# A change to a kernel

A Trainium2 kernel in Tile. Each change is traced through the code before it is run; then its result is given, and at the end why.

## The reference

~~~python
import math
import jax, jax.numpy as jnp
from jax import lax
import numpy as np
D_MODEL = 1024
BATCH = 1
SEQ = 512
DEPTH = 2
GRID_W = 64
NA_HEADS = 8
NA_HEAD_DIM = 64
NA_WIDTH = NA_HEADS * NA_HEAD_DIM
NA_WIN_R = 8
NA_WIN_C = 16
DA_HEADS = 4
DA_HEAD_DIM = 64
DA_V_DIM = 2 * DA_HEAD_DIM
DA_WIDTH = DA_HEADS * DA_V_DIM
MIX_WIDTH = NA_WIDTH + DA_WIDTH
IN_COLS = 4 * NA_WIDTH + 4 * DA_WIDTH
Q_BLOCK = 128
T5_BUCKETS = 32
T5_MAX_EXACT = 8
T5_MAX_DIST = 128
NORM_EPS = 1e-6
SUBLN_EPS = 1e-5
kernel_name = "hybrid_natten_diffattn_encoder"
def rmsnorm(x, g, eps=NORM_EPS):
    xf = x.astype(jnp.float32)
    y = xf * lax.rsqrt(jnp.mean(xf * xf, axis=-1, keepdims=True) + eps)
    return (y * g.astype(jnp.float32)).astype(x.dtype)
def t5_bucket(rel):
    n = T5_BUCKETS // 2
    ret = jnp.where(rel > 0, n, 0)
    a = jnp.abs(rel)
    small = a < T5_MAX_EXACT
    af = jnp.maximum(a, 1).astype(jnp.float32)
    large = T5_MAX_EXACT + (jnp.log(af / T5_MAX_EXACT) / math.log(T5_MAX_DIST / T5_MAX_EXACT)
                            * (n - T5_MAX_EXACT)).astype(jnp.int32)
    large = jnp.minimum(large, n - 1)
    return ret + jnp.where(small, a, large)
def neighborhood_attention(q, k, v, rpb):
    b, s, h, dh = q.shape
    rows = s // GRID_W
    wr = min(NA_WIN_R, rows)
    scale = dh ** -0.5
    def to_grid(t):
        return t.reshape(b, rows, GRID_W, h, dh).transpose(0, 3, 1, 2, 4)
    qg, kg, vg = to_grid(q), to_grid(k), to_grid(v)
    c = jnp.arange(GRID_W)
    cs = jnp.clip(c - NA_WIN_C // 2, 0, GRID_W - NA_WIN_C)
    col_idx = cs[:, None] + jnp.arange(NA_WIN_C)[None, :]
    col_bias_idx = col_idx - c[:, None] + (NA_WIN_C - 1)
    def row_step(r):
        rs = jnp.clip(r - wr // 2, 0, rows - wr)
        qr = lax.dynamic_index_in_dim(qg, r, axis=2, keepdims=False)
        kr = lax.dynamic_slice_in_dim(kg, rs, wr, axis=2)[:, :, :, col_idx]
        vr = lax.dynamic_slice_in_dim(vg, rs, wr, axis=2)[:, :, :, col_idx]
        row_bias_idx = rs + jnp.arange(wr) - r + (NA_WIN_R - 1)
        bias = rpb[:, row_bias_idx][:, :, col_bias_idx]
        bias = bias.transpose(0, 2, 1, 3).astype(jnp.float32)
        logits = jnp.einsum('bhcd,bhicjd->bhcij', qr, kr).astype(jnp.float32) * scale + bias[None]
        p = jax.nn.softmax(logits.reshape(b, h, GRID_W, wr * NA_WIN_C), axis=-1)
        p = p.reshape(b, h, GRID_W, wr, NA_WIN_C).astype(vr.dtype)
        return jnp.einsum('bhcij,bhicjd->bhcd', p, vr)
    out = lax.map(row_step, jnp.arange(rows))
    return out.transpose(1, 0, 3, 2, 4).reshape(b, s, h * dh)
def diff_attention(q, k, v, t5_table, lam, lam_init, subln_g):
    b, s, h, _, dh = q.shape
    nb = s // Q_BLOCK
    scale = dh ** -0.5
    qb = q.reshape(b, nb, Q_BLOCK, h, 2, dh).transpose(1, 0, 2, 3, 4, 5)
    kpos = jnp.arange(s)
    def block_step(args):
        qblk, i = args
        qpos = i * Q_BLOCK + jnp.arange(Q_BLOCK)
        bias = t5_table[t5_bucket(kpos[None, :] - qpos[:, None])]
        bias = bias.transpose(2, 0, 1).astype(jnp.float32)
        logits = jnp.einsum('bqhtd,bkhtd->bhtqk', qblk, k).astype(jnp.float32) * scale
        p = jax.nn.softmax(logits + bias[None, :, None], axis=-1)
        attn = (p[:, :, 0] - lam * p[:, :, 1]).astype(v.dtype)
        return jnp.einsum('bhqk,bkhe->bqhe', attn, v)
    out = lax.map(block_step, (qb, jnp.arange(nb)))
    out = out.transpose(1, 0, 2, 3, 4).reshape(b, s, h, DA_V_DIM)
    out = rmsnorm(out, subln_g, eps=SUBLN_EPS) * (1.0 - lam_init)
    return out.reshape(b, s, h * DA_V_DIM)
def setup_inputs(seed: int = 0) -> dict:
    key = jax.random.key(seed)
    ks = jax.random.split(key, 12)
    f32 = jnp.float32
    x = jax.random.normal(ks[0], (BATCH, SEQ, D_MODEL), f32)
    norm_g = 1.0 + 0.01 * jax.random.normal(ks[1], (DEPTH, D_MODEL), f32)
    w_in = jax.random.normal(ks[2], (DEPTH, D_MODEL, IN_COLS), f32) * D_MODEL ** -0.5
    na_rpb = 0.1 * jax.random.normal(ks[3], (DEPTH, NA_HEADS, 2 * NA_WIN_R - 1, 2 * NA_WIN_C - 1), f32)
    lambda_q1 = 0.1 * jax.random.normal(ks[4], (DEPTH, DA_HEAD_DIM), f32)
    lambda_k1 = 0.1 * jax.random.normal(ks[5], (DEPTH, DA_HEAD_DIM), f32)
    lambda_q2 = 0.1 * jax.random.normal(ks[6], (DEPTH, DA_HEAD_DIM), f32)
    lambda_k2 = 0.1 * jax.random.normal(ks[7], (DEPTH, DA_HEAD_DIM), f32)
    subln_g = 1.0 + 0.01 * jax.random.normal(ks[8], (DEPTH, DA_V_DIM), f32)
    t5_table = 0.1 * jax.random.normal(ks[9], (T5_BUCKETS, DA_HEADS), f32)
    w_out = jax.random.normal(ks[10], (DEPTH, MIX_WIDTH, D_MODEL), f32) * MIX_WIDTH ** -0.5
    final_g = 1.0 + 0.01 * jax.random.normal(ks[11], (D_MODEL,), f32)
    return {"x": x, "norm_g": norm_g, "w_in": w_in, "na_rpb": na_rpb,
            "lambda_q1": lambda_q1, "lambda_k1": lambda_k1,
            "lambda_q2": lambda_q2, "lambda_k2": lambda_k2,
            "subln_g": subln_g, "t5_table": t5_table,
            "w_out": w_out, "final_g": final_g}
def reference(x, norm_g, w_in, na_rpb, lambda_q1, lambda_k1, lambda_q2, lambda_k2,
              subln_g, t5_table, w_out, final_g):
    b, s, _ = x.shape
    A = NA_WIDTH
    o_b = 4 * NA_WIDTH
    Bw = DA_WIDTH
    for l in range(DEPTH):
        h = rmsnorm(x, norm_g[l])
        proj = h @ w_in[l]
        q_a = proj[..., 0:A].reshape(b, s, NA_HEADS, NA_HEAD_DIM)
        k_a = proj[..., A:2 * A].reshape(b, s, NA_HEADS, NA_HEAD_DIM)
        v_a = proj[..., 2 * A:3 * A].reshape(b, s, NA_HEADS, NA_HEAD_DIM)
        g_a = proj[..., 3 * A:4 * A]
        out_a = neighborhood_attention(q_a, k_a, v_a, na_rpb[l])
        q_b = proj[..., o_b:o_b + Bw].reshape(b, s, DA_HEADS, 2, DA_HEAD_DIM)
        k_b = proj[..., o_b + Bw:o_b + 2 * Bw].reshape(b, s, DA_HEADS, 2, DA_HEAD_DIM)
        v_b = proj[..., o_b + 2 * Bw:o_b + 3 * Bw].reshape(b, s, DA_HEADS, DA_V_DIM)
        g_b = proj[..., o_b + 3 * Bw:o_b + 4 * Bw]
        lam_init = 0.8 - 0.6 * math.exp(-0.3 * l)
        lam = (jnp.exp(jnp.sum(lambda_q1[l].astype(jnp.float32) * lambda_k1[l].astype(jnp.float32)))
               - jnp.exp(jnp.sum(lambda_q2[l].astype(jnp.float32) * lambda_k2[l].astype(jnp.float32)))
               + lam_init)
        out_b = diff_attention(q_b, k_b, v_b, t5_table, lam, lam_init, subln_g[l])
        y = jnp.concatenate([out_a * jax.nn.silu(g_a), out_b * jax.nn.silu(g_b)], axis=-1)
        x = x + y @ w_out[l]
    return rmsnorm(x, final_g)
_drawn_inputs = setup_inputs
def setup_inputs(seed=0):
    import zlib
    import numpy as np
    out = dict(_drawn_inputs(seed))
    spreads = {}
    factors = {'norm_g': 5.848, 'na_rpb': 7.171, 'lambda_q1': 2.965, 'subln_g': 8.0, 'final_g': 5.654}
    for name, (base, spread) in spreads.items():
        noise = np.random.default_rng([zlib.crc32(name.encode()), seed]).standard_normal(out[name].shape)
        drawn = base * np.exp(spread * noise) if base else spread * noise
        out[name] = __import__('jax').numpy.asarray(drawn.astype(out[name].dtype))
    for name, factor in factors.items():
        out[name] = (out[name] * factor).astype(out[name].dtype)
    return out
~~~

## The kernel

This version passes the check below. Parts that the changes do not touch are left out, as marked.

~~~python
import math
from contextlib import ExitStack
import concourse.bass as bass
import concourse.tile as tile
from concourse import mybir
from concourse.masks import make_identity
from concourse._compat import with_exitstack
F32 = mybir.dt.float32
F32R = mybir.dt.float32r
AF = mybir.ActivationFunctionType
ALU = mybir.AluOpType
PSUM = bass.MemoryType.PSUM
DRAM = bass.MemoryType.DRAM
P = 128
S = 512
D = 1024
DEPTH = 2
KC = D // P
ROWS = 8
GW = 64
NB = 4
# ... lines 22 to 36 stand in the diff
def _view(t, off, dims):
    return bass.AP(tensor=t.tensor, offset=t.offset + off, ap=[list(t.ap[0])] + [list(d) for d in dims])
@with_exitstack
def hybrid_encoder(ctx: ExitStack, tc: tile.TileContext, x, norm_g, w_in, na_rpb,
                   lambda_q1, lambda_k1, lambda_q2, lambda_k2,
                   subln_g, t5_table, w_out, final_g, out):
    nc = tc.nc
    const = ctx.enter_context(tc.tile_pool(name="const", bufs=1))
    big = ctx.enter_context(tc.tile_pool(name="big", bufs=2))
    wp = ctx.enter_context(tc.tile_pool(name="wp", bufs=2))
    qk = ctx.enter_context(tc.tile_pool(name="qk", bufs=2))
    w4 = ctx.enter_context(tc.tile_pool(name="w4", bufs=W4_BUFS))
    ypool = ctx.enter_context(tc.tile_pool(name="ypool", bufs=4))
    work = ctx.enter_context(tc.tile_pool(name="work", bufs=2))
    small = ctx.enter_context(tc.tile_pool(name="small", bufs=6))
    dram = ctx.enter_context(tc.tile_pool(name="dram", bufs=1, space=DRAM))
    ps_p = ctx.enter_context(tc.tile_pool(name="ps_p", bufs=3, space=PSUM))
    ps_s = ctx.enter_context(tc.tile_pool(name="ps_s", bufs=2, space=PSUM))
    ps_t = ctx.enter_context(tc.tile_pool(name="ps_t", bufs=2, space=PSUM))
    ps_v = ctx.enter_context(tc.tile_pool(name="ps_v", bufs=1, space=PSUM))
    V, A, G, T = nc.vector, nc.scalar, nc.gpsimd, nc.tensor
    g_first = w4.tile([1, D], F32, name="g_row", tag="w4k")
    A.dma_start(out=g_first, in_=norm_g[0:1, :])
    ident = const.tile([P, P], F32, name="ident")
    make_identity(nc, ident)
    nhalf = const.tile([P, NB], F32, name="nhalf")
    G.memset(nhalf, -0.5)
    ones_r = const.tile([P, 2], F32R, name="ones_r")
    A.activation(out=ones_r, in_=nhalf[:, 0:2], func=AF.Copy, scale=-2.0)
    one_row = const.tile([1, P], F32, name="one_row")
    V.memset(one_row, 1.0)
    def load_raw(src, hf):
# ... lines 69 to 125 stand in the diff
        V.tensor_reduce(out=sm, in_=pr, axis=mybir.AxisListType.X, op=ALU.add)
        A.activation(out=sm, in_=sm, func=AF.Exp)
        lam_init = 0.8 - 0.6 * math.exp(-0.3 * l)
# ... lines 129 to 136 stand in the diff
        A.copy(out=oh, in_=ps)
        V.tensor_tensor(out=ol, in0=ps, in1=oh.bitcast(F32), op=ALU.subtract)
    def rstd(ss):
        rs = small.tile([P, 1], F32, name="rs")
        G.tensor_tensor(out=rs, in0=ss, in1=nhalf[:, 0:1], op=ALU.pow)
        return rs
    def norm_stat(xt):
        junk = w4.tile([P, D], F32, name="w4k")
        ss = small.tile([P, 1], F32, name="ss")
        A.activation(out=junk, in_=xt, func=AF.Square, scale=1.0 / 32, accum_out=ss)
        G.tensor_scalar_add(ss, ss, 1e-6)
        return junk, rstd(ss)
    def spread(row):
        gps = [ps_s.tile([P, S], F32, name="st") for _ in range(2)]
# ... lines 151 to 162 stand in the diff
                kc = 4 * hf + i
                T.transpose(out=pt[:, i, :], in_=xn[:, kc * P:(kc + 1) * P], identity=ident)
            ks = slice(4 * hf, 4 * hf + 4)
            split(pt, hTh[:, ks, c0:c0 + P], hTl[:, ks, c0:c0 + P])
# ... lines 167 to 173 stand in the diff
        n = 0
        for a, b in ((wh, hTh), (wh, hTl), (wl, hTh)):
            for kc in range(KC):
# ... lines 177 to 193 stand in the diff
            q = qk.tile([P, S], F32R, name="qs", bufs=QK_BUFS)
            src = pp[64 * m:64 * m + 64, :]
            A.activation(out=q[0:64], in_=src, func=AF.Copy, scale=0.125)
            V.scalar_tensor_tensor(out=q[64:128], in0=src, scalar=0.125, in1=q[0:64].bitcast(F32),
                                   op0=ALU.mult, op1=ALU.subtract)
            res.append(q)
        return res
    def evac_k(pp, natural):
        kt = qk.tile([P, 4, S], F32R, name="kt", bufs=2)
        for m in range(2):
            src = pp[64 * m:64 * m + 64, :]
            kh, kl = kt[0:64, m, :], kt[0:64, 2 + m, :]
            if natural:
                src = src.rearrange("p (b r c) -> p b r c", r=ROWS, c=C8)
# ... lines 208 to 214 stand in the diff
        A.activation(out=th, in_=pp, func=AF.Tanh, scale=0.5)
# ... lines 216 to 317 stand in the diff
        seq += [(w_out[l, i], i == 3) for i in range(4)]
    W = Weights(seq)
    def norm_gain(src):
        g = w4.tile([P, D], F32, name="g_bc", tag="w4k")
        nc.sync.dma_start(out=g, in_=src.broadcast_to([P, D]))
        return [g[:, 0:S], g[:, S:D]]
    xs_d = dram.tile([NB, P, D], F32, name="xs_d")
    def x_load(t):
        xi = ypool.tile([P, D], F32, name="y")
        nc.sync.dma_start(out=xi, in_=x[t])
        return xi
# ... lines 329 to 332 left out
    def pinned(start):
        last = {}
        for i in nc.cur_bb.bb.instructions[start:]:
            behind(i, last.get(i.engine))
            last[i.engine] = i.name
        return last
    def held(start, last):
        for i in nc.cur_bb.bb.instructions[start:]:
            behind(i, last.get(i.engine))
    mark = len(nc.cur_bb.bb.instructions)
    xt = [x_load(0)]
    raws = [load_raw(W.seq[0][0], 0)]
# ... lines 345 to 349 left out
        wm = ps_v.tile([P, S], F32, name="pv")
# ... lines 351 to 353 left out
    gps = spread(g_first)
    warm(WARM[1])
    kh = [hTh[:, i] for i in range(KC)]
    kl = [hTl[:, i] for i in range(KC)]
    w = [wp.tile([P, KC, 256], F32R, name=nm) for nm in ("wh", "wl")]
    lo, hi = slice(0, 4), slice(4, 8)
    def conv0(ks, r):
        A.copy(out=w[0][:, ks, :], in_=r)
        G.tensor_tensor(out=w[1][:, ks, :], in0=r, in1=w[0][:, ks, :].bitcast(F32), op=ALU.subtract)
    ns = [norm_stat(xt[0])]
    conv0(lo, raws[0])
    ns.append(norm_stat(xt[1]))
# ... lines 366 to 378 stand in the diff
                for kc in range(k0, k0 + 4):
                    T.matmul(out=pp[:, 0:256], lhsT=h[kc][:, 64 + t * P:64 + t * P + P], rhs=b[:, kc, :],
                             start=(first and h is kh and kc == 0), stop=(not first and kc == KC - 1))
    for t in range(NB):
        pp = ps_p.tile([P, S], F32, name="pp")
        vb0_part(pp, t, (kh, kl), w[0], True)
        if t + 1 < NB:
            norm_apply(t + 1, xt[t + 1], gps, *ns[t + 1])
# ... lines 387 to 475 stand in the diff
            A.activation(out=pp, in_=xt[t][:, cs], func=AF.Square, scale=1.0 / 32,
# ... lines 477 to 494 stand in the diff
                out_part(pp, t, half, ws[half])
            out_sum(pp, t, 1)
            ss = small.tile([P, 1], F32, name="ss")
            V.tensor_scalar(out=ss, in0=sst[:, t, 0:1], scalar1=sst[:, t, 1:2], scalar2=1e-6,
                            op0=ALU.add, op1=ALU.add)
            rs = rstd(ss)
            if last:
                A.activation(out=xn[t][:, 0:384], in_=xn[t][:, 0:384], func=AF.Copy, scale=rs)
                V.tensor_scalar_mul(xn[t][:, 384:D], xn[t][:, 384:D], rs)
# ... lines 504 to 511 stand in the diff
def _blocked(x):
    return x.reshape(8, 8, 8, 1024).transpose(1, 0, 2, 3).reshape(4, 128, 1024)
def _raster(y):
    return y.reshape(8, 8, 8, 1024).transpose(1, 0, 2, 3).reshape(1, 512, 1024)
def _halves(w):
    k = w.shape[0] // 256
    return w.reshape(2, k, 128, w.shape[1]).transpose(0, 2, 1, 3).reshape(2, 128, 1024)
def _pack_in(w):
    import numpy as np
    base = {"VB": 3072, "VA": 1024, "GB": 3584, "GA": 1536}
# ... lines 522 to 563 left out
    return a if per_layer is None else np.stack([per_layer(z) for z in a])
def kernel(**inputs):
# ... lines 566 to 572 left out
    for name in _INS:
        a = _np.ascontiguousarray(_layout(name, inputs[name]))
        arrays[f"in_{name}_dram"] = a
        args.append(nc.dram_tensor(f"in_{name}_dram", a.shape, _mybir.dt.from_np(a.dtype), kind="ExternalInput").ap())
    for i, (shape, dtype) in enumerate(_OUTS):
        dt = _mybir.dt.from_np(_np.dtype(dtype))
        args.append(nc.dram_tensor(f"out_{i}_dram", shape, dt, kind="ExternalOutput").ap())
# ... lines 580 to 583 left out
~~~

## The check

Each version is built for the chip and then run in the instruction-level simulator with its race detector on. The run must end, and the outputs must be finite and agree with the reference within bounds. A version can fail by a data race, a semaphore race, a deadlock, NaN or inf, wrong values, a read of memory that it has not written, or a refusal by the build. The simulator fills memory that was never written with NaN and refuses most reads of bytes that still belong to an earlier tile. Tile gives a tile its slot at its first write; tiles of one tag take their slots in the order in which the code first writes them, while other ready work may be reordered; a deadlock over slots is found when the kernel is built.

## Change 1, to the kernel above

~~~diff
--- before.py
+++ after.py
@@ -22,15 +22,16 @@
 C8 = 8
 HW = S + 64
 NEG_BIG = 1e30
-W4_BUFS = 10
+W4_BUFS = 6
 WARM = (7, 2)
 WRAW_BUFS = 2
 QK_BUFS = 4
-ORDER = ("VB0", "QB0", "AB0", "QB1", "VB1", "AB1", "QB2", "GB0", "AB2", "QB3", "VA0", "AB3", "QA0", "GB1",
-         "AA0", "QA1", "VA1", "AA1", "QA2", "AA2", "QA3", "GA0", "AA3", "GA1")
+ORDER = ("VB0", "QB0", "QB1", "VB1", "QB2", "GB0", "QB3", "VA0", "QA0", "GB1",
+         "QA1", "VA1", "QA2", "QA3", "GA0", "GA1")
+FILL_B = 5400
+FILL_A = 7800
 A_TILES = ((0, 1), (1, 1), (2, 1), (0, 3))
-A_SLOT = ((0, 0, 256), (1, 1, 128), (2, 1, 128), (0, 1, 768))
-A_PV = ((1, 0, 128), (3, 256, 128), (0, 0, 384), (2, 128, 128))
+A_PV = ((1, 128, 128, 0, 128), (3, 640, 256, 256, 128), (0, 0, 768, 0, 384), (2, 384, 128, 128, 128))
 NA_BLOCKS = ((0, (0, 1, 2, 3)), (1, (0, 1, 2, 3)), (3, (2, 3, 0, 1)))
 UNITS = tuple(u + str(i) for u in ("VB", "VA", "QB", "QA", "GB", "GA") for i in range(4 if u[0] == "Q" else 2))
 T5_EDGES = (1, 2, 3, 4, 5, 6, 7, 8, 12, 16, 23, 32, 46, 64, 91, 512)
@@ -69,57 +70,69 @@
         r = wp.tile([P, 4, 256], F32, name="wraw", bufs=WRAW_BUFS)
         nc.sync.dma_start(out=r.rearrange("p k c -> p (k c)"), in_=src[hf])
         return r
-    def load_unit(src, raws=None, spare=False):
-        if spare:
-            wh, wl = (qk.tile([P, 4, S], F32R, name="kt", bufs=2).rearrange("p k (a c) -> p (k a) c", a=2)
-                      for _ in range(2))
-        else:
-            wh = wp.tile([P, KC, 256], F32R, name="wh")
-            wl = wp.tile([P, KC, 256], F32R, name="wl")
-        raws = raws or [None, None]
-        def conv(hf):
-            r = raws[hf] or load_raw(src, hf)
-            ks = slice(4 * hf, 4 * hf + 4)
-            A.copy(out=wh[:, ks, :], in_=r)
-            for i in range(2):
-                kh = slice(4 * hf + 2 * i, 4 * hf + 2 * i + 2)
-                (G if hf else V).tensor_tensor(out=wl[:, kh, :], in0=r[:, 2 * i:2 * i + 2, :], in1=wh[:, kh, :].bitcast(F32),
-                                op=ALU.subtract)
-        return (wh, wl), conv
+    soon = []
     class Weights:
         def __init__(self, seq):
             self.seq = seq
-            self.i = 0
-            self.ready = []
-        def prefetch(self):
-            if self.i < len(self.seq):
-                src, spare = self.seq[self.i]
-                w, conv = load_unit(src, spare=spare)
-                conv(0)
-                conv(1)
-                self.ready.append(w)
-                self.i += 1
-        def get(self):
-            if not self.ready:
-                self.prefetch()
-            return self.ready.pop(0)
-    bias_after, ba_after = {}, {}
+            self.raw = {}
+            self.work = []
+            self.ready = {}
+            self.taken = 0
+        def load(self, n, hf):
+            if n < len(self.seq):
+                self.raw[n, hf] = load_raw(self.seq[n][0], hf)
+        def queue(self, n):
+            if n >= len(self.seq):
+                return
+            if self.seq[n][1]:
+                wh, wl = (qk.tile([P, 4, S], F32R, name="kt", bufs=2).rearrange("p k (a c) -> p (k a) c", a=2)
+                          for _ in range(2))
+            else:
+                wh = wp.tile([P, KC, 256], F32R, name="wh")
+                wl = wp.tile([P, KC, 256], F32R, name="wl")
+            self.ready[n] = (wh, wl)
+            def hi(i):
+                r = self.raw[n, i // 2]
+                A.copy(out=wh[:, 2 * i:2 * i + 2, :], in_=r[:, 2 * (i % 2):2 * (i % 2) + 2, :])
+            def lo(i):
+                r = self.raw[n, i // 2]
+                ks = slice(2 * i, 2 * i + 2)
+                V.tensor_tensor(out=wl[:, ks, :], in0=r[:, 2 * (i % 2):2 * (i % 2) + 2, :],
+                                in1=wh[:, ks, :].bitcast(F32), op=ALU.subtract)
+                if i % 2:
+                    self.load(n + 1, i // 2)
+            for i in range(5):
+                self.work.append((n, [lambda i=i: lo(i - 1)] * (i > 0) + [lambda i=i: hi(i)] * (i < 4)))
+        def piece(self):
+            while soon:
+                soon.pop(0)()
+            if self.work:
+                for f in self.work.pop(0)[1]:
+                    f()
+        def take(self, ahead=1):
+            n = self.taken
+            self.taken += 1
+            while self.work and self.work[0][0] <= n:
+                self.piece()
+            for i in range(ahead):
+                self.queue(max(self.ready) + 1)
+            return self.ready.pop(n) if len(self.ready) > 1 else self.ready[n]
     def bias_b(h):
-        mark = len(nc.cur_bb.bb.instructions)
         y = work.tile([P, 560], F32, name="yb")
         nc.sync.dma_start(out=y, in_=t5_table[h])
-        held(mark, bias_after)
         return y
     def bias_a(l, h):
-        mark = len(nc.cur_bb.bb.instructions)
         ba = work.tile([P, 12 * 64], F32, name="ba")
         nc.sync.dma_start(out=ba, in_=na_rpb[l, h])
-        held(mark, ba_after)
         return ba
-    def lambdas(l):
+    def lambda_load(l):
         lv = work.tile([P, 4, 64], F32, name="lv", tag="s2", bufs=3)
         for i, t in enumerate((lambda_q1, lambda_k1, lambda_q2, lambda_k2)):
             nc.gpsimd.dma_start(out=lv[:, i, :], in_=t[l:l + 1, :].broadcast_to([P, 64]))
+        sg = const.tile([P, 1], F32, name=f"sg{l}")
+        nc.gpsimd.dma_start(out=sg, in_=subln_g[l:l + 1, :].rearrange("o d -> d o"))
+        return lv, sg
+    def lambdas(l, lv, sg):
         pr = work.tile([P, 2, 64], F32, name="pr", tag="s2", bufs=3)
         V.tensor_tensor(out=pr, in0=lv[:, 0::2, :], in1=lv[:, 1::2, :], op=ALU.mult)
         sm = small.tile([P, 2], F32, name="sm", bufs=1)
@@ -129,8 +142,6 @@
         nlam = const.tile([P, 1], F32, name=f"nlam{l}")
         V.tensor_tensor(out=nlam, in0=sm[:, 1:2], in1=sm[:, 0:1], op=ALU.subtract)
         V.tensor_scalar_add(nlam, nlam, -lam_init)
-        sg = const.tile([P, 1], F32, name=f"sg{l}")
-        nc.gpsimd.dma_start(out=sg, in_=subln_g[l:l + 1, :].rearrange("o d -> d o"))
         V.tensor_scalar_mul(sg, sg, 0.5 * (1.0 - lam_init))
         return nlam, sg
     def split(ps, oh, ol):
@@ -151,12 +162,13 @@
         for i, gp in enumerate(gps):
             T.matmul(out=gp, lhsT=one_row, rhs=row[:, i * S:(i + 1) * S], start=True, stop=True)
         return gps
-    def norm_apply(t, xt, gps, xn, rs):
-        c0 = 64 + t * P
+    def norm_scale(xt, gps, xn, rs):
         for hf in range(2):
             cs = slice(hf * S, (hf + 1) * S)
             V.scalar_tensor_tensor(out=xn[:, cs], in0=xt[:, cs], scalar=rs, in1=gps[hf],
                                    op0=ALU.mult, op1=ALU.mult)
+    def norm_turn(t, xn):
+        c0 = 64 + t * P
         for hf in range(2):
             pt = ps_t.tile([P, 4, P], F32, name="pt")
             for i in range(4):
@@ -167,7 +179,10 @@
         if t == NB - 1:
             for z in (hTh, hTl):
                 nc.sync.dma_start(out=z[:, :, 0:64].bitcast(F32), in_=z[:, :, S:HW].bitcast(F32))
-    def proj_fm(w, col, c0=64):
+    def norm_apply(t, xt, gps, xn, rs):
+        norm_scale(xt, gps, xn, rs)
+        norm_turn(t, xn)
+    def proj_fm(w, col, c0, done):
         wh, wl = w
         pp = ps_p.tile([P, S], F32, name="pp")
         cs = slice(col, col + P)
@@ -177,17 +192,21 @@
                 T.matmul(out=pp, lhsT=a[:, kc, cs], rhs=b[:, kc, c0:c0 + S],
                          start=(n == 0), stop=(n == 3 * KC - 1))
                 n += 1
-        return pp
-    def proj_tm(w, c0, lh, ll, order=range(KC)):
+                if n == 3 * KC:
+                    done(pp)
+                yield 230
+    def proj_tm(w, c0, done):
         wh, wl = w
         pp = ps_p.tile([P, S], F32, name="pp")
         n = 0
-        terms = ((lh, wh), (lh, wl), (ll, wh))
-        seq = [(kc, tm) for kc in order for tm in terms]
-        for n, (kc, (a, b)) in enumerate(seq):
-            T.matmul(out=pp[:, 0:256], lhsT=a[kc][:, c0:c0 + P], rhs=b[:, kc, :],
-                     start=(n == 0), stop=(n == 3 * KC - 1))
-        return pp
+        for kc in range(KC):
+            for a, b in ((kh, wh), (kh, wl), (kl, wh)):
+                T.matmul(out=pp[:, 0:256], lhsT=a[kc][:, c0:c0 + P], rhs=b[:, kc, :],
+                         start=(n == 0), stop=(n == 3 * KC - 1))
+                n += 1
+                if n == 3 * KC:
+                    done(pp)
+                yield 118
     def evac_q(pp):
         res = []
         for m in range(2):
@@ -208,7 +227,7 @@
                 kh, kl = (z.rearrange("p (r b c) -> p b r c", r=ROWS, c=C8) for z in (kh, kl))
             A.copy(out=kh, in_=src)
             V.tensor_tensor(out=kl, in0=src, in1=kh.bitcast(F32), op=ALU.subtract)
-        nc.sync.dma_start(out=kt[64:128].bitcast(F32), in_=kt[0:64].bitcast(F32))
+        soon.append(lambda: A.dma_start(out=kt[64:128].bitcast(F32), in_=kt[0:64].bitcast(F32)))
         return [(kt[:, m, :], kt[:, 2 + m, :]) for m in range(2)]
     def evac_gate(pp):
         th = work.tile([P, S], F32, name="th", bufs=2)
@@ -216,102 +235,145 @@
         u = work.tile([P, S], F32, name="u", bufs=2)
         V.scalar_tensor_tensor(out=u, in0=th, scalar=1.0, in1=pp, op0=ALU.add, op1=ALU.mult)
         return u
-    def attn_b(h, q, k, vt, yb, nlam, sg, yout):
-        pv = ps_v.tile([P, S], F32, name="pv")
-        for qp in range(2):
-            pth_v = w4.tile([P, 4, 256], F32R, name="pth", tag="w4k")
-            ptl_v = w4.tile([P, 4, 256], F32R, name="ptl", tag="w4k")
-            for qi in range(2):
-                qt = 2 * qp + qi
-                e = w4.tile([P, 2, S], F32, name="w4k")
-                mn = small.tile([P, 2], F32, name="mn")
-                z = small.tile([P, 2], F32, name="z")
-                for m in range(2):
-                    st = ps_s.tile([P, S], F32, name="st")
-                    kh, kl = k[m]
-                    T.matmul(out=st, lhsT=q[m][:, qt * P:(qt + 1) * P], rhs=kh, start=True, stop=False)
-                    T.matmul(out=st, lhsT=q[m][:, qt * P:(qt + 1) * P], rhs=kl, start=False, stop=True)
-                    lt = work.tile([P, S], F32, name="lt", bufs=2)
-                    V.tensor_tensor_reduce(out=lt, in0=st, in1=yb[:, 48 - 16 * qt:560 - 16 * qt],
-                                           scale=-1.0, scalar=3e38, op0=ALU.add, op1=ALU.min,
-                                           accum_out=mn[:, m:m + 1])
-                    A.activation(out=e[:, m, :].rearrange("p (b r c) -> p b r c", r=ROWS, c=C8),
-                                 in_=lt.rearrange("p (r b c) -> p b r c", r=ROWS, c=C8),
-                                 func=AF.Exp, bias=mn[:, m:m + 1], scale=-1.0, accum_out=z[:, m:m + 1])
-                rz = small.tile([P, 2], F32, name="rz")
-                V.reciprocal(out=rz, in_=z)
-                V.tensor_scalar_mul(rz[:, 1:2], rz[:, 1:2], nlam)
-                A.activation(out=e[:, 0, :], in_=e[:, 0, :], func=AF.Copy, scale=rz[:, 0:1])
-                V.scalar_tensor_tensor(out=e[:, 0, :], in0=e[:, 1, :], scalar=rz[:, 1:2], in1=e[:, 0, :],
-                                       op0=ALU.mult, op1=ALU.add)
-                pt = ps_t.tile([P, 4, P], F32, name="pt")
-                for kt in range(4):
-                    T.transpose(out=pt[:, kt, :], in_=e[:, 0, kt * P:(kt + 1) * P], identity=ident)
-                split(pt, pth_v[:, :, qi * P:(qi + 1) * P], ptl_v[:, :, qi * P:(qi + 1) * P])
+    late, later = [], []
+    def run(jobs):
+        while jobs:
+            jobs.pop(0)()
+    def attn_b(h, q, k, vt, yb, nlam, sg, yout, fill, finished):
+        pair = {}
+        def weigh(qp):
+            if qp == 0:
+                pair["pv"] = ps_v.tile([P, S], F32, name="pv")
+            pv, (ph, pl) = pair["pv"], pair[qp]
             n = 0
             for kt in range(4):
-                for vs, pp in ((0, pth_v), (0, ptl_v), (1, pth_v)):
+                for vs, pp in ((0, ph), (0, pl), (1, ph)):
                     T.matmul(out=pv[:, qp * 256:(qp + 1) * 256], lhsT=vt[:, kt, h % 2, vs, :], rhs=pp[:, kt, :],
                              start=(n == 0), stop=(n == 11))
                     n += 1
-        sq, su = (work.tile([64, S], F32, name=nm, tag="s2", bufs=3) for nm in ("sq", "su"))
-        A.activation(out=sq, in_=pv[0:64], func=AF.Square)
-        A.activation(out=su, in_=pv[64:P], func=AF.Square)
-        V.tensor_tensor(out=sq, in0=sq, in1=su, op=ALU.add)
-        A.activation(out=yout, in_=pv, func=AF.Copy, scale=sg)
-        sr = work.tile([P, S], F32R, name="sr", tag="s2", bufs=3)
-        A.copy(out=sr[0:64], in_=sq)
-        V.tensor_tensor(out=sr[64:P], in0=sq, in1=sr[0:64].bitcast(F32), op=ALU.subtract)
-        T.matmul(out=pv[0:2, :], lhsT=ones_r, rhs=sr, start=True, stop=True)
-        row = work.tile([1, S], F32, name="row", tag="th", bufs=2)
-        V.tensor_scalar(out=row, in0=pv[0:1, :], scalar1=1.0 / P, scalar2=1e-5, op0=ALU.mult, op1=ALU.add)
-        ms = small.tile([P, 4], F32, name="ms")
-        nc.gpsimd.dma_start(out=ms, in_=row.rearrange("o (p a) -> o p a", a=4))
-        rs = small.tile([P, 4], F32, name="rsb")
-        G.tensor_tensor(out=rs, in0=ms, in1=nhalf, op=ALU.pow)
-        rs_d = dram.tile([1, S], F32, name="rs_d", bufs=2)
-        nc.gpsimd.dma_start(out=rs_d.rearrange("o (p a) -> (o p) a", a=4), in_=rs)
-        rb = work.tile([P, S], F32, name="rb", tag="u", bufs=2)
-        nc.gpsimd.dma_start(out=rb, in_=rs_d.broadcast_to([P, S]))
-        G.tensor_tensor(out=yout, in0=yout, in1=rb, op=ALU.mult)
-    def attn_a(l, hd, half, q, k, vt, s_out):
-        ba = bias_a(l, hd)
-        ptt = [w4.tile([P, 4, 256], F32R, name=nm, tag="w4k") for nm in ("pth", "ptl")]
+            if qp == 1:
+                close(pv)
+        def close(pv):
+            sq, su = (work.tile([64, S], F32, name=nm, tag="s2", bufs=3) for nm in ("sq", "su"))
+            A.activation(out=sq, in_=pv[0:64], func=AF.Square)
+            A.activation(out=su, in_=pv[64:P], func=AF.Square)
+            V.tensor_tensor(out=sq, in0=sq, in1=su, op=ALU.add)
+            A.activation(out=yout, in_=pv, func=AF.Copy, scale=sg)
+            sr = work.tile([P, S], F32R, name="sr", tag="s2", bufs=3)
+            A.copy(out=sr[0:64], in_=sq)
+            V.tensor_tensor(out=sr[64:P], in0=sq, in1=sr[0:64].bitcast(F32), op=ALU.subtract)
+            later.append(lambda: head_norm(pv, sr))
+        def head_norm(pv, sr):
+            T.matmul(out=pv[0:2, :], lhsT=ones_r, rhs=sr, start=True, stop=True)
+            row = work.tile([1, S], F32, name="row", tag="th", bufs=2)
+            V.tensor_scalar(out=row, in0=pv[0:1, :], scalar1=1.0 / P, scalar2=1e-5, op0=ALU.mult, op1=ALU.add)
+            ms = small.tile([P, 4], F32, name="ms")
+            nc.gpsimd.dma_start(out=ms, in_=row.rearrange("o (p a) -> o p a", a=4))
+            rs = small.tile([P, 4], F32, name="rsb")
+            G.tensor_tensor(out=rs, in0=ms, in1=nhalf, op=ALU.pow)
+            rs_d = dram.tile([1, S], F32, name="rs_d", bufs=2)
+            nc.gpsimd.dma_start(out=rs_d.rearrange("o (p a) -> (o p) a", a=4), in_=rs)
+            rb = work.tile([P, S], F32, name="rb", tag="u", bufs=2)
+            nc.gpsimd.dma_start(out=rb, in_=rs_d.broadcast_to([P, S]))
+            G.tensor_tensor(out=yout, in0=yout, in1=rb, op=ALU.mult)
+            finished()
+        for qt in range(4):
+            qp, qi = divmod(qt, 2)
+            if qi == 0:
+                pair[qp] = [w4.tile([P, 4, 256], F32R, name=nm, tag="w4k") for nm in ("pth", "ptl")]
+            e = w4.tile([P, 2, S], F32, name="w4k")
+            mn = small.tile([P, 2], F32, name="mn")
+            z = small.tile([P, 2], F32, name="z")
+            sts = []
+            for m in range(2):
+                st = ps_s.tile([P, S], F32, name="st")
+                sts.append(st)
+                for i in range(2):
+                    T.matmul(out=st, lhsT=q[m][:, qt * P:(qt + 1) * P], rhs=k[m][i], start=(i == 0), stop=(i == 1))
+            for m, st in enumerate(sts):
+                lt = work.tile([P, S], F32, name="lt", bufs=2)
+                V.tensor_tensor_reduce(out=lt, in0=st, in1=yb[:, 48 - 16 * qt:560 - 16 * qt],
+                                       scale=-1.0, scalar=3e38, op0=ALU.add, op1=ALU.min,
+                                       accum_out=mn[:, m:m + 1])
+                A.activation(out=e[:, m, :].rearrange("p (b r c) -> p b r c", r=ROWS, c=C8),
+                             in_=lt.rearrange("p (r b c) -> p b r c", r=ROWS, c=C8),
+                             func=AF.Exp, bias=mn[:, m:m + 1], scale=-1.0, accum_out=z[:, m:m + 1])
+            W.piece()
+            rz = small.tile([P, 2], F32, name="rz")
+            V.reciprocal(out=rz, in_=z)
+            A.activation(out=e[:, 0, :], in_=e[:, 0, :], func=AF.Copy, scale=rz[:, 0:1])
+            V.tensor_scalar_mul(rz[:, 1:2], rz[:, 1:2], nlam)
+            V.scalar_tensor_tensor(out=e[:, 0, :], in0=e[:, 1, :], scalar=rz[:, 1:2], in1=e[:, 0, :],
+                                   op0=ALU.mult, op1=ALU.add)
+            fill(700)
+            run(later)
+            W.piece()
+            fill(700)
+            run(late)
+            W.piece()
+            fill(FILL_B - 1400)
+            pt = ps_t.tile([P, 4, P], F32, name="pt")
+            for kt in range(4):
+                T.transpose(out=pt[:, kt, :], in_=e[:, 0, kt * P:(kt + 1) * P], identity=ident)
+            split(pt, *(z[:, :, qi * P:(qi + 1) * P] for z in pair[qp]))
+            if qi == 1:
+                late.append(lambda qp=qp: weigh(qp))
+    def attn_a(hd, half, q, k, vt, ba, s_out, fill, finished):
+        ptt = [w4.tile([P, 8, P], F32R, name=nm, tag="w4k") for nm in ("pth", "ptl")]
         z = small.tile([P, 4], F32, name="za")
+        mn = small.tile([P, 4], F32, name="mna")
+        rz = small.tile([P, 4], F32, name="rza")
+        sts, es = [], []
         for j, (k0, dk) in enumerate(A_TILES):
-            st = ps_s.tile([P, S], F32, name="st")
+            if j % 2 == 0:
+                sts.append(ps_s.tile([P, S], F32, name="st"))
+            st = sts[-1][:, (j % 2) * 256:(j % 2) * 256 + 256]
             for i in range(2):
-                T.matmul(out=st[:, 0:256], lhsT=q[:, j * P:(j + 1) * P],
+                T.matmul(out=st, lhsT=q[:, j * P:(j + 1) * P],
                          rhs=k[i].rearrange("p (t c) -> p t c", c=P)[:, k0:k0 + dk + 1:dk, :],
                          start=(i == 0), stop=(i == 1))
-            e = work.tile([P, 256], F32, name="ea", bufs=3)
-            mn = small.tile([P, 1], F32, name="mna")
+        for j in range(4):
+            st = sts[j // 2][:, (j % 2) * 256:(j % 2) * 256 + 256]
+            e = work.tile([P, 256], F32, name="ea", bufs=4)
+            es.append(e)
             i0 = (0, 4, 4, 8)[j]
-            V.tensor_tensor_reduce(out=e, in0=st[:, 0:256],
-                                   in1=ba[:, 64 * i0:64 * i0 + 256],
-                                   scale=-1.0, scalar=3e38, op0=ALU.add, op1=ALU.min, accum_out=mn)
-            A.activation(out=e, in_=e, func=AF.Exp, bias=mn, scale=-1.0, accum_out=z[:, j:j + 1])
-            rz = small.tile([P, 1], F32, name="rza")
-            V.reciprocal(out=rz, in_=z[:, j:j + 1])
-            A.activation(out=e, in_=e, func=AF.Copy, scale=rz)
+            V.tensor_tensor_reduce(out=e, in0=st, in1=ba[:, 64 * i0:64 * i0 + 256],
+                                   scale=-1.0, scalar=3e38, op0=ALU.add, op1=ALU.min, accum_out=mn[:, j:j + 1])
+            A.activation(out=e, in_=e, func=AF.Exp, bias=mn[:, j:j + 1], scale=-1.0, accum_out=z[:, j:j + 1])
+        W.piece()
+        for j in range(0, 4, 2):
+            V.reciprocal(out=rz[:, j:j + 2], in_=z[:, j:j + 2])
+            V.tensor_scalar_mul(es[j], es[j], rz[:, j:j + 1])
+            A.activation(out=es[j + 1], in_=es[j + 1], func=AF.Copy, scale=rz[:, j + 1:j + 2])
+        fill(900)
+        run(later)
+        W.piece()
+        fill(1000)
+        run(late)
+        W.piece()
+        fill((FILL_A - 1900) // 2)
+        W.piece()
+        fill((FILL_A - 1900) // 2)
+        for g in range(2):
             pt = ps_t.tile([P, 4, P], F32, name="pt")
-            for i in range(2):
-                T.transpose(out=pt[:, i, :], in_=e[:, i * P:(i + 1) * P], identity=ident)
-            t0, sl, stp = A_SLOT[j]
-            oh, ol = (_view(p, t0 * 256 + sl * P, [[stp, 2], [1, P]]) for p in ptt)
-            split(pt[:, 0:2, :], oh, ol)
-        pv = ps_v.tile([P, S], F32, name="pv")
-        for n, (t, q0, dq) in enumerate(A_PV):
-            for i, pp in enumerate(ptt):
-                T.matmul(out=_view(pv, q0, [[dq, 2], [1, P]]), lhsT=vt[:, t, hd % 4, :],
-                         rhs=pp[:, t, :].rearrange("p (a b) -> p a b", b=P),
-                         start=(n == 0 and i == 0), stop=(n == 3 and i == 1))
-        tmp = work.tile([P, S], F32, name="tmpa", tag="s2", bufs=3)
-        lo = 64 * half
-        hi = 64 - lo
-        A.activation(out=tmp[lo:lo + 64], in_=pv[hi:hi + 64], func=AF.Copy, scale=0.5)
-        V.scalar_tensor_tensor(out=s_out[lo:lo + 64], in0=pv[lo:lo + 64], scalar=0.5, in1=tmp[lo:lo + 64],
-                               op0=ALU.mult, op1=ALU.add)
+            for i in range(4):
+                T.transpose(out=pt[:, i, :], in_=es[2 * g + i // 2][:, (i % 2) * P:(i % 2 + 1) * P], identity=ident)
+            split(pt, *(z[:, 4 * g:4 * g + 4, :] for z in ptt))
+        def weigh():
+            pv = ps_v.tile([P, S], F32, name="pv")
+            for n, (t, o, d, q0, dq) in enumerate(A_PV):
+                for i, pp in enumerate(ptt):
+                    T.matmul(out=_view(pv, q0, [[dq, 2], [1, P]]), lhsT=vt[:, t, hd % 4, :],
+                             rhs=_view(pp, o, [[d, 2], [1, P]]),
+                             start=(n == 0 and i == 0), stop=(n == 3 and i == 1))
+            tmp = work.tile([P, S], F32, name="tmpa", tag="s2", bufs=3)
+            lo = 64 * half
+            hi = 64 - lo
+            A.activation(out=tmp[lo:lo + 64], in_=pv[hi:hi + 64], func=AF.Copy, scale=0.5)
+            V.scalar_tensor_tensor(out=s_out[lo:lo + 64], in0=pv[lo:lo + 64], scalar=0.5, in1=tmp[lo:lo + 64],
+                                   op0=ALU.mult, op1=ALU.add)
+            finished()
+        late.append(weigh)
     seq = []
     for l in range(DEPTH):
         seq += [(w_in[l, UNITS.index(u)], False) for u in ORDER if u in UNITS]
@@ -366,13 +428,13 @@
     norm_apply(0, xt[0], gps, *ns[0])
     conv0(hi, raws[1])
     ns.append(norm_stat(xt[2]))
-    W.i = 1
     vb0 = big.tile([P, NB, 2, 2, P], F32R, name="v")
     def vb0_evac(t, pp):
         split(pp[:, 0:256].rearrange("p (h d) -> p h d", h=2), vb0[:, t, :, 0, :], vb0[:, t, :, 1, :])
-    w1, conv1 = load_unit(W.seq[1][0], [load_raw(W.seq[1][0], hf) for hf in range(2)])
-    W.ready.append(w1)
-    W.i = 2
+    for hf in range(2):
+        W.load(1, hf)
+    W.queue(1)
+    W.taken = 1
     def vb0_part(pp, t, hs, b, first):
         for k0 in (0, 4):
             for h in hs:
@@ -387,89 +449,119 @@
         vb0_part(pp, t, (kh,), w[1], False)
         if t == 0:
             ns.append(norm_stat(xt[3]))
-        if t in (1, 2):
-            conv1(t - 1)
+        if t:
+            W.piece()
+            W.piece()
         vb0_evac(t, pp)
-    first = pinned(mark)
-    mark = len(nc.cur_bb.bb.instructions)
-    lams = [lambdas(l) for l in range(DEPTH)]
-    held(mark, first)
-    bias_after.update(first)
+    loads = [lambda_load(l) for l in range(DEPTH)]
+    lams = []
     for l in range(DEPTH):
-        yp = [ypool.tile([P, 2, S], F32, name="y") for _ in range(4)]
+        yp = {i: ypool.tile([P, 2, S], F32, name="y") for i in (2, 3, 0, 1)}
         ys = [yp[i // 2][:, i % 2, :] for i in range(8)]
-        def next_w():
-            w = W.get()
-            W.prefetch()
-            return w
-        def proj_v(nh, c0):
-            w = next_w()
-            v = big.tile([P, NB, nh, 2, 256 // nh], F32R, name="v")
-            for t in range(NB):
-                pp = proj_tm(w, c0 + t * P, kh, kl)
-                split(pp[:, 0:256].rearrange("p (h d) -> p h d", h=nh), v[:, t, :, 0, :], v[:, t, :, 1, :])
-            return v
-        def proj_qk(nat):
-            w = next_w()
-            q = evac_q(proj_fm(w, 0))
-            return q, evac_k(proj_fm(w, P, 64 if nat else 0), nat)
-        def gates(c0):
-            w = next_w()
-            for c in (c0, c0 + 1):
-                u = evac_gate(proj_fm(w, (c % 2) * P))
-                G.tensor_tensor(out=ys[c], in0=ys[c], in1=u, op=ALU.mult)
-        def att_b(h, v):
-            attn_b(h, *qk_t.pop(0), v, bias_b(h), nlam, sg, ys[4 + h])
-        def att_a(p, v):
-            q, k = qk_t.pop(0)
-            v2 = v.rearrange("p t h s d -> p t h (s d)")
-            for half in range(2):
-                attn_a(l, 2 * p + half, half, q[half], k[half], v2, ys[p])
-        qk_t = []
         vs = {"VB0": vb0} if l == 0 else {}
+        qks, gate, out_done = {}, {}, {}
+        def finished(c, parts):
+            out_done[c] = out_done.get(c, 0) + 1
+            if out_done[c] == parts:
+                out_done[c] = True
+                gated(c)
+        def gated(c):
+            if out_done.get(c) is True and c in gate:
+                G.tensor_tensor(out=ys[c], in0=ys[c], in1=gate.pop(c), op=ALU.mult)
+        def keep_gate(c, pp):
+            gate[c] = evac_gate(pp)
+            gated(c)
+        def unit(u):
+            kind, i = u[:2], int(u[2])
+            if u in vs:
+                return
+            w = W.take()
+            if kind in ("VB", "VA"):
+                nh, c0 = (2, 64) if kind == "VB" else (4, 0)
+                v = big.tile([P, NB, nh, 2, 256 // nh], F32R, name="v")
+                for t in range(NB):
+                    yield from proj_tm(w, c0 + t * P, lambda pp, t=t: split(
+                        pp[:, 0:256].rearrange("p (h d) -> p h d", h=nh), v[:, t, :, 0, :], v[:, t, :, 1, :]))
+                vs[u] = v
+            elif kind in ("QB", "QA"):
+                qq = []
+                yield from proj_fm(w, 0, 64, lambda pp: qq.extend(evac_q(pp)))
+                nat = kind == "QB"
+                yield from proj_fm(w, P, 64 if nat else 0, lambda pp: qks.update({u: (qq, evac_k(pp, nat))}))
+            else:
+                c = 2 * i + (4 if kind == "GB" else 0)
+                for m in range(2):
+                    yield from proj_fm(w, m * P, 64, lambda pp, m=m: keep_gate(c + m, pp))
+        def units():
+            for u in ORDER:
+                yield from unit(u)
+        flow = units()
+        def fill(ns):
+            while ns > 0:
+                step = next(flow, None)
+                if step is None:
+                    return
+                ns -= step
+        def fill_with_weights(ns):
+            while ns > 0:
+                W.piece()
+                fill(min(ns, 2300))
+                ns -= 2300
+        if l:
+            fill_with_weights(48 * 118)
+            turn()
+            fill_with_weights(48 * 118)
+        fill_with_weights(24 * 230)
+        if l == 0:
+            lams = [lambdas(i, *loads[i]) for i in range(DEPTH)]
+        yb = bias_b(0)
+        fill_with_weights(24 * 230)
         nlam, sg = lams[l]
-        for n, u in enumerate(ORDER):
-            kind, i = u[:2], int(u[2])
-            if kind in ("VB", "VA") and u not in vs:
-                vs[u] = proj_v(*((2, 64) if kind == "VB" else (4, 0)))
-            elif kind in ("QB", "QA"):
-                qk_t.append(proj_qk(kind == "QB"))
-            elif kind == "AB":
-                att_b(i, vs["VB%d" % (i // 2)])
-            elif kind == "AA":
-                att_a(i, vs["VA%d" % (i // 2)])
-            elif kind in ("GB", "GA"):
-                gates(2 * i + (4 if kind == "GB" else 0))
-            if n == 0 and l == 0:
-                W.prefetch()
-            if u == "QB3" and l == 0:
-                sp = [i for i in nc.cur_bb.bb.instructions if i.engine == nc.sync.engine][-1]
-                ba_after[sp.engine] = sp.name
-        yTh, yTl = ([w4.tile([P, 2, S], F32R, name=nm, tag="w4k") for _ in range(4)] for nm in ("yTh", "yTl"))
-        for c in (4, 5, 6, 7, 0, 1, 2, 3):
-            split(ys[c], yTh[c // 2][:, c % 2, :], yTl[c // 2][:, c % 2, :])
+        fill_with_weights(24 * 230)
+        for h in range(4):
+            b, yb = yb, (bias_b(h + 1) if h < 3 else None)
+            if h == 3:
+                ba = bias_a(l, 0)
+            attn_b(h, *qks["QB%d" % h], vs["VB%d" % (h // 2)], b, nlam, sg, ys[4 + h], fill,
+                   lambda h=h: finished(4 + h, 1))
+        yTh, yTl = ([None] * 4, [None] * 4)
+        def y_split(c):
+            i = c // 2
+            if c % 2 == 0:
+                for z, nm in ((yTh, "yTh"), (yTl, "yTl")):
+                    z[i] = w4.tile([P, 2, S], F32R, name=nm, tag="yT" if i > 1 else "w4k", bufs=4 if i > 1 else W4_BUFS)
+            split(ys[c], yTh[i][:, c % 2, :], yTl[i][:, c % 2, :])
+        for hd in range(8):
+            b, ba = ba, (bias_a(l, hd + 1) if hd < 7 else None)
+            p, half = divmod(hd, 2)
+            q, k = qks["QA%d" % p]
+            if hd >= 4:
+                y_split(hd)
+            attn_a(hd, half, q[half], k[half], vs["VA%d" % (p // 2)].rearrange("p t h s d -> p t h (s d)"),
+                   b, ys[p], fill, lambda p=p: finished(p, 2))
+        fill(1 << 30)
+        run(later)
         last = l == DEPTH - 1
-        gps = norm_gain(final_g.rearrange("(o d) -> o d", o=1) if last else norm_g[l + 1:l + 2, :])
-        xt = []
-        for t in range(NB):
+        xt = [None] * NB
+        def residual(t):
             if l == 0:
-                xt.append(x_load(t))
+                xt[t] = x_load(t)
             else:
-                xi = ypool.tile([P, D], F32, name="y")
-                nc.sync.dma_start(out=xi, in_=xs_d[t])
-                xt.append(xi)
-        xn = [x2[:, i, :] for x2 in [big.tile([P, 2, D], F32, name="xn", tag="v") for _ in range(2)] for i in range(2)]
+                xt[t] = ypool.tile([P, D], F32, name="y")
+                nc.sync.dma_start(out=xt[t], in_=xs_d[t])
+        residual(0)
+        residual(1)
         sst = small.tile([P, NB, 2], F32, name="sst", bufs=1)
-        yh, yl = ([y[:, i, :] for y in yt for i in range(2)] for yt in (yTh, yTl))
         def half_k(z):
             return z.rearrange("p (k a) c -> p k (a c)", a=2)
         def out_part(pp, t, half, ws):
             wh, wl = ws
             for kc in range(4):
                 k = 4 * (1 - half) + kc
-                for i, (a, b) in enumerate(((yh, wh), (yh, wl), (yl, wh))):
-                    T.matmul(out=pp, lhsT=a[k][:, t * P:(t + 1) * P], rhs=b[:, kc, :],
+                for i, (a, b) in enumerate(((yTh, wh), (yTh, wl), (yTl, wh))):
+                    T.matmul(out=pp, lhsT=a[k // 2][:, k % 2, t * P:(t + 1) * P], rhs=b[:, kc, :],
                              start=(half + kc + i == 0), stop=(half == 1 and kc == 3 and i == 2))
+                W.piece() if kc % 2 else None
         def out_sum(pp, t, un):
             cs = slice(un * S, (un + 1) * S)
             V.tensor_tensor(out=xt[t][:, cs], in0=pp, in1=xt[t][:, cs], op=ALU.add)
@@ -477,18 +569,28 @@
                          accum_out=sst[:, t, un:un + 1])
             if last:
                 V.tensor_tensor(out=xn[t][:, cs], in0=xt[t][:, cs], in1=gps[un], op=ALU.mult)
-        def next_w():
-            w = W.get()
-            W.prefetch()
-            return [half_k(z) for z in w]
-        pps = [ps_p.tile([P, S], F32, name="pp") for _ in range(3)] + [ps_v.tile([P, S], F32, name="pv")]
-        for half in range(2):
-            ws = next_w()
-            for t in range(NB):
-                out_part(pps[t], t, half, ws)
-                if half == 1:
-                    out_sum(pps[t], t, 0)
-        ws = [next_w() for _ in range(2)]
+        pps = [ps_p.tile([P, S], F32, name="pp") for _ in range(3)]
+        ws = [half_k(z) for z in W.take()]
+        out_part(pps[0], 0, 0, ws)
+        run(late)
+        out_part(pps[1], 1, 0, ws)
+        for c in (0, 1):
+            y_split(c)
+        out_part(pps[2], 2, 0, ws)
+        for c in (2, 3):
+            y_split(c)
+        residual(2)
+        residual(3)
+        gps = norm_gain(final_g.rearrange("(o d) -> o d", o=1) if last else norm_g[l + 1:l + 2, :])
+        xn = [x2[:, i, :] for x2 in [big.tile([P, 2, D], F32, name="xn", tag="v") for _ in range(2)] for i in range(2)]
+        pps.append(ps_v.tile([P, S], F32, name="pv"))
+        out_part(pps[3], 3, 0, ws)
+        ws = [half_k(z) for z in W.take(2)]
+        for t in range(NB):
+            out_part(pps[t], t, 1, ws)
+            out_sum(pps[t], t, 0)
+        ws = [[half_k(z) for z in W.take(0)]]
+        ws.append([half_k(z) for z in W.take()])
         for t in range(NB):
             pp = ps_p.tile([P, S], F32, name="pp")
             for half in range(2):
@@ -504,8 +606,12 @@
                 for p0 in (0, 64):
                     nc.sync.dma_start(out=out[t, p0:p0 + 64], in_=xn[t][p0:p0 + 64])
             else:
+                norm_scale(xt[t], gps, xn[t], rs)
                 nc.sync.dma_start(out=xs_d[t], in_=xt[t])
-                norm_apply(t, xt[t], gps, xn[t], rs)
+                if t:
+                    norm_turn(t - 1, xn[t - 1])
+        turn = None if last else lambda z=xn[NB - 1]: norm_turn(NB - 1, z)
+    pinned(mark)
 _INS = ['x', 'norm_g', 'w_in', 'na_rpb', 'lambda_q1', 'lambda_k1', 'lambda_q2', 'lambda_k2',
         'subln_g', 't5_table', 'w_out', 'final_g']
 _OUTS = [((4, 128, 1024), 'float32')]
~~~

### Trace

1. Hunks in order.
 - Constants: `W4_BUFS` 10 to 6, `A_SLOT` gone, `A_PV` five-tuples, `ORDER` without attention entries, `FILL_B`/`FILL_A` new.
 - `Weights`: raw loads, conversion pieces and unit takes are split (tags `wraw`, `wh`, `wl`, `kt`); `soon` list.
 - `lambda_load` split from `lambdas`; `norm_apply` split in scale and turn.
 - `proj_fm`/`proj_tm` become generators (tag `pp`).
 - `evac_k` defers its DMA, now on the ACT queue.
 - `attn_b`, `attn_a`: deferred `weigh`, `head_norm`, `fill`; two tiles share an `st` bank; `ea` bufs 3 to 4.
 - Layer loop: `unit`, `gate`, `finished`, `y_split` with new tag `yT`, output phase reordered, `turn` carried over, one `pinned(mark)` at the end.

2. What pinning implies. `pinned(mark)` chains each engine's instructions in written order. Any slot whose last access is written after the first write of the tile that needs it can deadlock, and a read written before its producer would meet unwritten bytes. So each tag needs counting in written order.

3. Weights. `queue(1)` makes five work entries; the VB0 loop calls `W.piece()` twice for t=1,2,3, six times, so all five run. `lo(1)` loads (2,0) after `hi(0)`, `hi(1)`, `lo(0)`, `lo(1)` have read raw (1,0); `lo(3)` loads (2,1). Two `wraw` slots suffice. `take` for n=1 queues 2, whose `wh` takes unit 0's slot after VB0's last matmul. Each later `take` in `unit` comes after the preceding unit's last matmul. Output: take n=16 queues 17; `take(2)` at n=17 queues 18 (slot of 16) and 19 (spare `kt`); `take(0)` gives 18; the next gives 19 and queues 20 (slot of 17). At n=39, `queue(40)` returns and `self.ready[n]` serves. Closed.

4. Are the units ready when read? At 230 per step, `fill(700)` makes 4 steps and `fill(4000)` 18; at 118, 6 and 34. Layer 0: 72 steps give QB0 and QB1's q. Head 0 ends with QB2 at step 25, head 1 with QB3 at 33, head 2 with QA0 at 35, head 3 with QA1 at 43. An A head makes 4+5+13+13 steps at 230, or 8+9+25+25 at 118. VA1 ends in hd 1, QA2's K in hd 2, QA3's K in hd 4; these are needed at hd 4, hd 4 and hd 6. Each `qks[...]` and `vs[...]` exists before its lookup.

5. Layer 1 begins with `fill_with_weights(48 * 118)`: chunks of 20, 20 and 10, so 50 steps, two into t=2 of VB0. Do they read columns not yet turned? `norm_turn(2)` was written in the t=3 trip, and t=2 reads only its block. `turn()` follows before t=3. QB0 then runs two steps early, after `turn()`. Closed; the remaining counts shift by two steps.

6. Tag `qs`, 4 slots. QB2's q is written in head 0, qt3, third fill; head 0's last q reads are the qt3 matmuls at the top of that trip. QB3's and QA0's fall likewise in qt3 of heads 1 and 2. QA1's q comes in qt3 of head 3 (second fill; layer 1, first fill), still after the matmuls. QA3's comes in hd 3 after its matmuls. The margin is small but the order holds.

7. Tag `kt`, 2 slots. QB2's K arrives in head 1 qt0, QB3's in head 2, QA0's in head 3, QA1's in hd 0, QA2's in hd 2, QA3's in hd 4; each displaced tile's last matmul is earlier. Is `kt[64:128]` written before it is read? `soon` empties at the next `W.piece()`: QB0's at the third `fill_with_weights`, QB1's in head 0 qt1, QA2's in hd 3. All precede the reading head.

8. Tag `v`, 2 slots. VA0 displaces VB0, last read by head 1's `weigh(1)` in head 2 qt0 `run(late)`. VA0's step 24 is in qt1 in layer 0. In layer 1, VA0 makes 27 steps in qt0's third fill, which comes after `run(late)`. VA1's step 24 falls in hd 0 after `run(late)`, which releases VB1. `xn` is written after hd 7's weigh; layer 1's VB0 uses the first `xn` pair, already turned, and VB1 comes after `turn()`.

9. Tag `w4k`, 6 slots. In B: two pth/ptl plus `e`; `weigh(0)` runs in qt2 before the next pair is written. In A: hd's pair is weighed in hd+1 before the new split. At the end: hd 7's pair is freed by `run(late)`, then yT[0], yT[1] (four) and `g_bc`, five. Start: `g_row` and four junk tiles, five. `yT` holds the four tiles of i=2,3. Closed.

10. `pv`, one slot. Head h's `pv` is last read by `head_norm`, in `run(later)` of the next head's qt1, before `weigh(0)` in qt2. Head 3's is read in hd 1's `run(later)`, before hd 0's weigh is written in `run(late)`. hd 7's weigh precedes `pps[3]`. `pp` holds three output groups with the flow exhausted.

11. Tags `u`, `th`, `s2`, `y`. Gate c=5 is held through head_norm(1)'s `rb`: two slots. c=4 and c=6 arrive after their head_norm; c=7 is held alone with `rb`. GA's c=3 may wait with no `rb`. `sr` held plus `tmpa` stays within 3. `residual(0)`, `residual(1)` take yp[2], yp[3], last read by `y_split(7)`; `residual(2)`, `residual(3)` follow `y_split(3)`. `y_split(4)` follows gate and head_norm in hd 4.

12. `A_PV` values. Slot 2j+i holds (q0,k0),(q0,k1),(q1,k1),(q1,k2),(q2,k2),(q2,k3),(q3,k0),(q3,k3). t=1: 128 and 256 to q0,q1. t=3: 640 and 896 to q2,q3. t=0: 0 and 768 to q0,q3. t=2: 384 and 512 to q1,q2. All match. The first start clears the bank's bits, t=1 and t=3 overwrite, then t=0 and t=2 add.

13. Shared `st` bank. The j=1 start clears bits over the bank, not data, as the Trainium skill's PSUM page says, and j=0's group is already closed. All four tiles' matmuls precede the V reads in order, and Tile serialises a bank between engines, so no collision.

14. Space. `w4` is 6+4 tiles of 4096 B, equal to 10 before; `ea` adds 1024 B. Bytes: ident 512, hT 36864 (inferred, allocation left out), big 16384, wp 40960, qk 24576, w4 40960, y 16384, work 33152, one_row 512, small constants 192, small 10×6×32=1920, sm and sst 64: 212480. The Trainium skill's SBUF page gives about 208 KiB usable, 212992. It fits by a few hundred bytes, with left-out lines uncounted.

15. Operands. The new ACT DMA copies SBUF to SBUF in one dtype; V, ACT operands in `attn_a` are SBUF or single PSUM inputs; no Pool instruction gains PSUM. `sg` is loaded in `lambda_load` before `lambdas` scales it. No illegal operand.

16. Forecast: no fault found. The riskiest new access is layer 1's VA0 write in head 2 qt0, closed by `run(late)` standing before `fill(FILL_B - 1400)`. The remaining doubt is the narrow space margin.

Verdict before the run: it passes the check (chance of passing: 86 in 100).

### Result

The version passed the check. It also gave the right result on a Trainium2 chip.

## Why change 1 passed

A near version gave wrong values:

~~~text
output 0 (1, 512, 1024): relative error 7.817e-01 (under 2e-2 is asked for); farthest at (0, 111, 926): -8.691412925720215 for 22.860305786132812
~~~

From that version to this one (the hunks that bear on the fault; 7 others are left out):

~~~diff
--- before.py
+++ after.py
@@ -29,8 +29,8 @@
 ORDER = ("VB0", "QB0", "QB1", "VB1", "QB2", "GB0", "QB3", "VA0", "QA0", "GB1",
          "QA1", "VA1", "QA2", "QA3", "GA0", "GA1")
-FILL_B = 5600
-FILL_A = 8300
+FILL_B = 5400
+FILL_A = 7800
 A_TILES = ((0, 1), (1, 1), (2, 1), (0, 3))
-A_PV = ((1, 128, 128, 0, 128), (3, 384, 256, 256, 128), (0, 0, 768, 0, 384), (2, 384, 128, 128, 128))
+A_PV = ((1, 128, 128, 0, 128), (3, 640, 256, 256, 128), (0, 0, 768, 0, 384), (2, 384, 128, 128, 128))
 NA_BLOCKS = ((0, (0, 1, 2, 3)), (1, (0, 1, 2, 3)), (3, (2, 3, 0, 1)))
 UNITS = tuple(u + str(i) for u in ("VB", "VA", "QB", "QA", "GB", "GA") for i in range(4 if u[0] == "Q" else 2))
~~~

The place that most easily breaks is the key-tile map of `attn_a`. With `A_SLOT` gone, the transposes go straight into slot 2j+i, so `A_PV` alone must say where each pair lies. By `A_TILES` the slots hold (q0,k0), (q0,k1), (q1,k1), (q1,k2), (q2,k2), (q2,k3), (q3,k0), (q3,k3). The entry `(3, 640, 256, 256, 128)` reads element 640, slot 5, and 896, slot 7. These are q2 and q3 against key tile 3, written to columns 256 and 384. The other three entries also match.

The near version had 384 there. It read slot 3, (q1,k2), into q2 and slot 5, (q2,k3), into q3, and both were multiplied by the values of key tile 3. All those bytes are written, so the numbers stay finite: the message gives relative error 7.817e-01. The message names no line; the cause follows from the index arithmetic in the code. The other listed edits move work in the written order and were not run apart from this one, but none changes which operand a product takes.

The kernel before the change used another layout, in which `A_SLOT` and `A_PV` were written as a pair. The new version also ran right on the chip.

The trace in hindsight. The forecast was right. Step 12 decided it: it recounts the eight slots and checks all four `A_PV` entries, including 640 and 896, the entry that the near version had wrong. Step 16 names the `v` slot as riskiest, which also holds, but no run shown broke there.

Step 5 is false in "the remaining counts shift by two steps": layer 1 ends head 0 with QB2 at step 28, against 25 in layer 0, and head 3 with QA1 at 46, against 43, a shift of three.

Step 14 rests partly on the left-out allocation of `hTh` and `hTl`; its sum recounts to 212480, and the passing build settles the space doubt.

To carry over. When a change drops a table that placed tiles and lets a loop index place them, recompute every offset and stride of the remaining table from the loop, naming the pair in each slot; a wrong offset inside a fully written tile reads written data and shows only as wrong values.
